# A change to a kernel

A Trainium2 kernel in raw Bass for eight cores. Each change is traced through the code before it is run; then its result is given, and at the end why.

## The reference

~~~python
import jax, jax.numpy as jnp
from jax import lax
import numpy as np
D_MODEL = 2048
BATCH = 4
SEQ = 2048
DEPTH = 1
CHUNK = 64
PLE_DIM = 256
EPS = 1e-6
MIX_A = D_MODEL // 2
CONV_GROUPS = 8
CONV_WIDTH = 3
MIX_B = D_MODEL // 2
GLA_HEADS = 4
GLA_DK_TOTAL = MIX_B // 2
GLA_DK = GLA_DK_TOTAL // GLA_HEADS
GLA_DV = MIX_B // GLA_HEADS
GLA_GATE_RANK = 16
GLA_TAU = 16.0
D_FF = ((8 * D_MODEL // 3 + 255) // 256) * 256
IN_SPLITS = (MIX_A, MIX_A, MIX_A,
             GLA_DK_TOTAL, GLA_DK_TOTAL, MIX_B, MIX_B, GLA_GATE_RANK,
             D_MODEL, D_MODEL)
IN_COLS = sum(IN_SPLITS)
kernel_name = "hybrid_shortconv_gla_gated_merge_block"
def rms_norm(x, gain):
    xf = x.astype(jnp.float32)
    y = xf * lax.rsqrt(jnp.mean(xf * xf, axis=-1, keepdims=True) + EPS)
    return (y * gain.astype(jnp.float32)).astype(x.dtype)
def short_conv_branch(u_x, u_b, u_c, conv_w, w_out):
    u = u_c * u_x
    y = lax.conv_general_dilated(
        u, conv_w[:, None, :].astype(u.dtype), window_strides=(1,),
        padding=[(CONV_WIDTH - 1, 0)],
        dimension_numbers=('NWC', 'WIO', 'NWC'),
        feature_group_count=MIX_A)
    return (u_b * y) @ w_out
def gla_branch(q, k, v, og, a_lr, w_alpha_up, b_alpha_up, head_gain, w_out):
    out_dtype = v.dtype
    bsz, seq = q.shape[0], q.shape[1]
    n = seq // CHUNK
    f32 = jnp.float32
    z = a_lr.astype(f32) @ w_alpha_up.astype(f32) + b_alpha_up.astype(f32)
    log_a = jax.nn.log_sigmoid(z) / GLA_TAU
    shp_k = (bsz, n, CHUNK, GLA_HEADS, GLA_DK)
    q = q.astype(f32).reshape(shp_k) * (GLA_DK ** -0.5)
    k = k.astype(f32).reshape(shp_k)
    v = v.astype(f32).reshape(bsz, n, CHUNK, GLA_HEADS, GLA_DV)
    b = jnp.cumsum(log_a.reshape(shp_k), axis=2)
    b_last = b[:, :, -1:]
    mid = b[:, :, CHUNK // 2:CHUNK // 2 + 1]
    a_fwd = jnp.einsum('bnthd,bnshd->bnhts', q * jnp.exp(b - mid), k * jnp.exp(mid - b))
    a_rev = jnp.einsum('bnthd,bnshd->bnhts', q * jnp.exp(mid - b), k * jnp.exp(b - mid))
    lower = jnp.tril(jnp.ones((CHUNK, CHUNK), dtype=bool))
    att = jnp.where(lower, a_fwd, a_rev)
    o_intra = jnp.einsum('bnhts,bnshv->bnthv', att, v)
    u_c = jnp.einsum('bnshd,bnshv->bnhdv', k * jnp.exp(b_last - b), v)
    decay = jnp.exp(b_last[:, :, 0])
    def step(state, inp):
        dec, upd = inp
        return dec[..., None] * state + upd, state
    s0 = jnp.zeros((bsz, GLA_HEADS, GLA_DK, GLA_DV), f32)
    _, s_in = lax.scan(step, s0, (jnp.moveaxis(decay, 1, 0), jnp.moveaxis(u_c, 1, 0)))
    s_in = jnp.moveaxis(s_in, 0, 1)
    o_inter = jnp.einsum('bnthd,bnhdv->bnthv', q * jnp.exp(b), s_in)
    o = (o_intra + o_inter).reshape(bsz, seq, GLA_HEADS, GLA_DV)
    o = o * lax.rsqrt(jnp.mean(o * o, axis=-1, keepdims=True) + EPS) * head_gain.astype(f32)
    o = o.reshape(bsz, seq, MIX_B) * jax.nn.silu(og.astype(f32))
    return o.astype(out_dtype) @ w_out
def setup_inputs(seed: int = 0) -> dict:
    key = jax.random.key(seed)
    ks = jax.random.split(key, 24)
    f32 = jnp.float32
    def nrm(k, shape, scale):
        return jax.random.normal(k, shape, f32) * scale
    def gain(k, dim):
        return 1.0 + 0.05 * jax.random.normal(k, (DEPTH, dim), f32)
    return {
        "x": nrm(ks[0], (BATCH, SEQ, D_MODEL), 1.0),
        "p": nrm(ks[1], (DEPTH, BATCH, SEQ, PLE_DIM), 1.0),
        "w_in": nrm(ks[2], (DEPTH, D_MODEL, IN_COLS), D_MODEL ** -0.5),
        "conv_w": nrm(ks[3], (DEPTH, CONV_WIDTH, MIX_A), CONV_WIDTH ** -0.5),
        "w_a_out": nrm(ks[4], (DEPTH, MIX_A, D_MODEL), MIX_A ** -0.5),
        "w_alpha_up": nrm(ks[5], (DEPTH, GLA_GATE_RANK, GLA_DK_TOTAL), GLA_GATE_RANK ** -0.5),
        "b_alpha_up": nrm(ks[6], (DEPTH, GLA_DK_TOTAL), 0.1),
        "gla_head_gain": gain(ks[7], GLA_DV),
        "w_b_out": nrm(ks[8], (DEPTH, MIX_B, D_MODEL), MIX_B ** -0.5),
        "w_mix_out": nrm(ks[9], (DEPTH, D_MODEL, D_MODEL), D_MODEL ** -0.5),
        "g_pre_mix": gain(ks[10], D_MODEL),
        "g_post_mix": gain(ks[11], D_MODEL),
        "g_pre_ffn": gain(ks[12], D_MODEL),
        "g_post_ffn": gain(ks[13], D_MODEL),
        "w_ff_gate": nrm(ks[14], (DEPTH, D_MODEL, D_FF), D_MODEL ** -0.5),
        "w_ff_up": nrm(ks[15], (DEPTH, D_MODEL, D_FF), D_MODEL ** -0.5),
        "w_ff_down": nrm(ks[16], (DEPTH, D_FF, D_MODEL), D_FF ** -0.5),
        "g_pre_ple": gain(ks[17], D_MODEL),
        "g_post_ple": gain(ks[18], D_MODEL),
        "w_ple_gate": nrm(ks[19], (DEPTH, D_MODEL, D_MODEL), D_MODEL ** -0.5),
        "w_ple_proj": nrm(ks[20], (DEPTH, PLE_DIM, D_MODEL), PLE_DIM ** -0.5),
    }
def reference(x, p, w_in, conv_w, w_a_out, w_alpha_up, b_alpha_up, gla_head_gain,
              w_b_out, w_mix_out, g_pre_mix, g_post_mix, g_pre_ffn, g_post_ffn,
              w_ff_gate, w_ff_up, w_ff_down, g_pre_ple, g_post_ple,
              w_ple_gate, w_ple_proj):
    split_idx = [int(c) for c in np.cumsum(IN_SPLITS)[:-1]]
    for i in range(DEPTH):
        h = rms_norm(x, g_pre_mix[i])
        proj = h @ w_in[i]
        (a_x, a_b, a_c, q, k, v, og, a_lr, gate_a, gate_b) = jnp.split(proj, split_idx, axis=-1)
        y_a = short_conv_branch(a_x, a_b, a_c, conv_w[i], w_a_out[i])
        y_b = gla_branch(q, k, v, og, a_lr, w_alpha_up[i], b_alpha_up[i],
                         gla_head_gain[i], w_b_out[i])
        mix = jax.nn.sigmoid(gate_a) * y_a + jax.nn.sigmoid(gate_b) * y_b
        x = x + rms_norm(mix @ w_mix_out[i], g_post_mix[i])
        h = rms_norm(x, g_pre_ffn[i])
        f = (jax.nn.silu(h @ w_ff_gate[i]) * (h @ w_ff_up[i])) @ w_ff_down[i]
        x = x + rms_norm(f, g_post_ffn[i])
        h = rms_norm(x, g_pre_ple[i])
        e = jax.nn.sigmoid(h @ w_ple_gate[i]) * (p[i] @ w_ple_proj[i])
        x = x + rms_norm(e, g_post_ple[i])
    return x
~~~

## The kernel

This version passes the check below. Parts that the changes do not touch are left out, as marked.

~~~python
import numpy as np
from contextlib import ExitStack
import ml_dtypes
import concourse.bass as bass
import concourse.mybir as mybir
from concourse.bass_utils import run_bass_kernel_spmd
F32 = mybir.dt.float32
BF16 = mybir.dt.bfloat16
AF = mybir.ActivationFunctionType
ALU = mybir.AluOpType
D = 2048
DFF = 5632
# ... lines 13 to 15 left out
QSCALE = 128 ** -0.5
TAU = 1.0 / 16.0
# ... lines 18 to 22 left out
class Buf:
    __slots__ = ("name", "w", "r", "base")
    def __init__(self, name, base=None):
        self.name = name
        self.w = {}
        self.r = {}
        self.base = dict(base) if base else {}
# ... lines 30 to 34 left out
class Eng:
    def __init__(self, name, sem):
        self.name = name
        self.sem = sem
        self.count = 0
        self.waited = {}
        self.prog = []
class Prog:
    def __init__(self, nc):
        self.nc = nc
        self.semcount = {}
        self.engs = {
            "pe": Eng("pe", "c_pe"),
            "act": Eng("act", "c_act"),
            "dve": Eng("dve", "c_dve"),
            "sp": Eng("sp", None),
            "pool": Eng("pool", None),
        }
        self.semnames = ["c_pe", "c_act", "c_dve"]
# ... lines 54 to 62 left out
    def _needs(self, E, reads, writes, partw):
# ... lines 64 to 74 left out
        for s, v in need.items():
            if E.name == "pe" and s == "c_pe":
                continue
            if E.waited.get(s, 0) < v:
                waits.append((s, v))
# ... lines 80 to 91 left out
    def emit(self, en, fn, reads=(), writes=(), partw=(), inc=True):
        E = self.engs[en]
        reads, writes, partw = self._flat(reads), self._flat(writes), self._flat(partw)
        if en != "pe":
            bank_r = [b for b in reads if b.name.startswith("bank")]
            if bank_r:
                reads = [b for b in reads if not b.name.startswith("bank")]
                writes = list(writes) + bank_r
        waits = self._needs(E, reads, writes, partw)
        if inc:
            E.count += 1
            ev = (E.sem, E.count)
            incs = [(E.sem, 1)]
        else:
            assert en == "pe"
            ev = (E.sem, E.count + 1)
            incs = []
        E.prog.append((waits, fn, incs))
        self._mark(ev, reads, writes, partw)
    def dma(self, en, sem, fn, reads=(), writes=(), partw=()):
        E = self.engs[en]
        if sem not in self.semcount:
            self.semcount[sem] = 0
            self.semnames.append(sem)
        reads, writes, partw = self._flat(reads), self._flat(writes), self._flat(partw)
# ... lines 117 to 119 left out
        E.prog.append((waits, fn, [(sem, 16)]))
        self._mark(ev, reads, writes, partw)
    def final_wait(self, en, sems):
        E = self.engs[en]
        waits = [(s, self.semcount[s]) for s in sems if self.semcount.get(s, 0) > 0]
        E.prog.append((waits, None, []))
# ... lines 126 to 147 left out
class Region:
    def __init__(self, lo, hi, ap, base):
        self.lo, self.hi, self.ap, self.base = lo, hi, ap, base
        self.bufs = []
# ... lines 152 to 155 left out
class Mem:
    def __init__(self, nc, nbytes):
        self.t = nc.alloc_sbuf_tensor("arena", [128, nbytes // 4], F32)
        self.free = [(0, nbytes)]
        self.past = []
# ... lines 161 to 172 left out
    def take(self, nbytes, dt=F32, pat=None, top=False, **kw):
        need = (nbytes + 63) // 64 * 64
        holes = sorted(self.free, reverse=top)
        for a, b in holes:
            if b - a >= need:
                lo = b - need if top else a
                self.free.remove((a, b))
                if lo > a:
                    self.free.append((a, lo))
                if lo + need < b:
                    self.free.append((lo + need, b))
                return Region(lo, lo + need, self.view(lo, nbytes, dt, pat, **kw), self.events(lo, lo + need))
        raise AssertionError(f"no room for {nbytes}: {sorted(self.free)}")
# ... lines 186 to 193 left out
    def drop(self, *regions):
        for r in regions:
            self.past.append((r.lo, r.hi, r.bufs))
            self.free.append((r.lo, r.hi))
        merged = []
        for a, b in sorted(self.free):
            if merged and merged[-1][1] == a:
                merged[-1] = (merged[-1][0], b)
            else:
                merged.append((a, b))
        self.free = merged
def build_program():
    nc = bass.Bass("TRN2", target_bir_lowering=False)
    P = Prog(nc)
# ... lines 208 to 216 left out
    w_v = din("w_v", [2, 128, 8192])
    w_og = din("w_og", [2, 128, 8192])
# ... lines 219 to 226 left out
    waug_d = din("waug", [33, 512])
    hg_d = din("hg", [1, 256])
    ident_d = din("ident", [128, 128], BF16)
    mfr_d = din("mfr", [128, 256], BF16)
    cm_d = din("cm", [128, 512])
    out_d = nc.dram_tensor("out", [NTOK, D], F32, kind="ExternalOutput").ap()
    x1_d = nc.dram_tensor("x1s", [NTOK, D], F32, kind="Internal").ap()
    M = Mem(nc, 212800)
    banks = [nc.alloc_psum_tensor(f"bank{i}", [128, 512], F32) for i in range(8)]
    bankbufs = [Buf(f"bank{i}") for i in range(8)]
    class Banks:
        def __init__(self, which):
            self.which = which
            self.n = 0
        def next(self):
            i = self.which[self.n % len(self.which)]
            self.n += 1
            return banks[i], bankbufs[i]
    every = Banks(list(range(8)))
    dense = Banks([0, 1, 2, 3])
    little = Banks([4, 5, 6, 7])
    def const(nbytes, dt=F32, pat=None, **kw):
        return M.take(nbytes, dt, pat, **kw).ap
    ident = const(256, BF16)
    gcol = const(192, F32, "p (a b) -> p a b", a=3)
    convw = const(96, F32, "p (a b) -> p a b", a=8)
    ones = const(64, F32)
    stats = const(8 * 4 * 4, F32, "p (a b) -> p a b", a=8)
    ssqp = const(8 * 4 * 4, F32, "p (a b) -> p a b", a=8)
    hstat = const(8 * 4 * 4, F32, "p (a b) -> p a b", a=8)
    nbt = const(64, F32)
    rpost = const(64, F32)
    uh = const(64, F32)
    hTh = const(16 * 2 * 2, BF16, "p (k t) -> p k t", k=16)
    ring_lo = M.take(RING).lo
    B0 = ring_lo + RING
    gla_r = M.take(1024 + 2048 + 2048 + 512)
    hgb, waug, cmask = [M.view(gla_r.lo + a, b, F32) for a, b in ((0, 1024), (1024, 2048), (3072, 2048))]
    mfr = M.view(gla_r.lo + 5120, 512, BF16, "p (a b) -> p a b", a=2)
    cb = gla_r.buf("consts")
# ... lines 267 to 269 left out
    hstb = [Buf(f"hst{i}") for i in range(8)]
# ... lines 271 to 276 left out
    def wload(src):
        n = src.shape[-1]
        nbytes = (n * 2 + 63) // 64 * 64
        if ring["at"] + nbytes > RING:
            ring["at"] = 0
        lo, hi = ring["at"], ring["at"] + nbytes
        ring["at"] = hi
        base = {}
        kept = []
        for a, b, x in ring["live"]:
            if a < hi and lo < b:
                merge(base, x.all_events())
            else:
                kept.append((a, b, x))
        buf = Buf("w", base)
        ring["live"] = kept + [(lo, hi, buf)]
        flat = M.view(ring_lo + lo, n * 2, BF16)
        j = ring["n"] % len(wsems)
        ring["n"] += 1
        P.dma("pool", f"w{j}", lambda e: e.dma_start(out=flat, in_=src, max_dma_last_dim=8192), writes=[buf, wsems[j]])
        return flat, buf
    def wfixed(region, name, src):
        b = region.buf(name)
        P.dma("pool", f"wf_{name}", lambda e: e.dma_start(out=region.ap, in_=src, max_dma_last_dim=8192), writes=[b])
        return b
    def k3(flat, k):
        return flat.rearrange("p (k c) -> p k c", k=k)
    def act(out, in_, func, reads, writes=(), partw=(), **kw):
        P.emit("act", lambda e: e.activation(out=out, in_=in_, func=func, **kw), reads=reads, writes=writes, partw=partw)
    def tt(out, in0, in1, op, reads, writes=(), partw=()):
        P.emit("dve", lambda e: e.tensor_tensor(out=out, in0=in0, in1=in1, op=op), reads=reads, writes=writes, partw=partw)
    def stt(out, in0, scalar, in1, op0, op1, reads, writes=(), partw=()):
        P.emit("dve", lambda e: e.scalar_tensor_tensor(out=out, in0=in0, scalar=scalar, in1=in1, op0=op0, op1=op1), reads=reads, writes=writes, partw=partw)
    def mm(out_ap, bb, pairs, reads, first=True, start=True, stop=True):
        n = len(pairs)
        for j, (l, r) in enumerate(pairs):
            P.emit("pe", lambda e, l=l, r=r, j=j: e.matmul(out_ap, lhsT=l, rhs=r, start=(start and j == 0), stop=(stop and j == n - 1)),
                   reads=reads if j == 0 else (), writes=[bb] if (j == 0 and first) else (),
                   partw=[bb] if (j == 0 and not first) else (), inc=(j == n - 1))
    def transposes(bk, bb, ins, reads):
        ptv = bk[:, :].bitcast(BF16)
        n = len(ins)
        for j, a in enumerate(ins):
            P.emit("pe", lambda e, j=j, a=a: e.transpose(out=ptv[:, j * 128:(j + 1) * 128], in_=a, identity=ident),
                   reads=list(reads) + [cb] if j == 0 else (), writes=[bb] if j == 0 else (), inc=(j == n - 1))
        return ptv
    def rstd_ops(st, sb, n):
        act(st[:, 1:2], st[:, 0:1], AF.Ln, [sb], [sb], scale=1.0 / n, bias=EPS)
        act(st[:, 2:3], st[:, 1:2], AF.Exp, [sb], [sb], scale=-0.5)
    for dst, src in [(ident, ident_d), (gcol, gcol_d.rearrange("p (a b) -> p a b", a=3)),
                     (mfr, mfr_d.rearrange("p (a b) -> p a b", a=2)),
                     (convw, convw_d.rearrange("p (a b) -> p a b", a=8)),
                     (waug[0:33, :], waug_d), (cmask, cm_d)]:
# ... lines 330 to 333 left out
    class Stage:
        def __init__(self, name, n, nbytes, dt):
            self.regs = [M.take(nbytes, dt) for _ in range(n)]
            self.bufs = [r.buf(f"{name}{j}") for j, r in enumerate(self.regs)]
            self.name = name
            self.n = 0
        def next(self):
            j = self.n % len(self.regs)
            self.n += 1
            return j, self.regs[j].ap, self.bufs[j]
        def drop(self):
            M.drop(*self.regs)
    def load_tile(stage, src, row, reads=()):
# ... lines 347 to 357 left out
        for half in range(2):
# ... lines 359 to 363 left out
        for ptv, bb, half in tps:
# ... lines 365 to 399 left out
    for n, i in enumerate(order):
        nxt = order[n + 1] if n < 7 else None
# ... lines 402 to 412 left out
    def alr(half, hTx, hTxb):
        ts = slice(half * 512, (half + 1) * 512)
        bk, bb = dense.next()
        mm(bk[0:16, :], bb, [(wal[:, k, :], hTx[:, k, ts]) for k in range(16)], [walb, hTxb[half * 4:half * 4 + 4]])
        act(aug[0:16, ts], bk[0:16, :], AF.Copy, [bb], [augb[half]])
    def softplus(half, h, pool, sp, spb):
        bk, bb = pool.next()
        mm(bk[:, :], bb, [(waug[0:33, h * 128:(h + 1) * 128], aug[0:33, half * 512:(half + 1) * 512])], [augb[half], cb])
        act(sp, bk[:, :], AF.Exp, [bb], [spb], scale=-1.0)
        act(sp, sp, AF.Ln, [spb], [spb], bias=1.0)
    def scan(out, data0, data1, reads, writes):
        P.emit("dve", lambda e: e.tensor_tensor_scan(out=out, data0=data0, data1=data1, initial=0.0, op0=ALU.mult, op1=ALU.add),
               reads=reads, writes=writes)
# ... lines 426 to 429 left out
    def prefix_half(half, n0, between):
        alr(half, hTp, hTpb)
        def decay(h):
            sp, spb = ep_r[h % 2].ap, epb[h % 2]
            C, Cb = ep_r[2 + h % 4].ap, epb[2 + h % 4]
# ... lines 435 to 442 left out
        def flip(h):
            bk, bb = little.next()
            kdT = kdT_r[h % 2].ap
            ptv = transposes(bk, bb, [kdT[:, i * 128:(i + 1) * 128] for i in range(4)], [kdTb[h % 2]])
            act(kdp[:, half * 4:half * 4 + 4, h * 128:(h + 1) * 128], ptv[:, 0:512].rearrange("p (i t) -> p i t", i=4), AF.Copy,
# ... lines 448 to 450 left out
        for h in range(4):
            bk, bb = dense.next()
            mm(bk[:, :], bb, [(wk[:, k, h * 128:(h + 1) * 128], hTp[:, k, half * 512:(half + 1) * 512]) for k in range(16)],
# ... lines 454 to 456 left out
            tt(kdT_r[h % 2].ap, bk[:, :], ep_r[2 + h % 4].ap, ALU.mult, [bb, epb[2 + h % 4]], [kdTb[h % 2]])
# ... lines 458 to 461 left out
    def between_b(h):
# ... lines 463 to 470 left out
        norm_ev(norm_tp(little, xnp[i].ap, xnpb[i]), 0, hTp[:, :, i * 128:(i + 1) * 128], hTpb[i])
    prefix_half(1, 4, between_b)
    P.emit("dve", lambda e: e.tensor_copy(out=hTh, in_=hTp[:, :, 1022:1024]), reads=[hTpb[7]], writes=[hThb])
# ... lines 474 to 477 left out
    def o_prep(i):
        _, xn, xnb = xn_own.next()
# ... lines 480 to 489 left out
    GT_r = M.take(16384, BF16, "p (c d) -> p c d", c=16)
    GT = GT_r.ap
    GTb = GT_r.buf("GT")
    o_prep(0)
    for c in range(16):
        bk, bb = dense.next()
        mm(bk[:, :], bb, [(xnp[i].ap[:, c * 128:(c + 1) * 128], kdp[:, i, :]) for i in order],
           [[xnpb[i] for i in order], [kdpb[i] for i in order]])
        act(GT[:, c, :], bk[:, :], AF.Copy, [bb], partw=[GTb], scale=gcol[:, 0, c:c + 1])
        if c % 2 == 1:
# ... lines 500 to 502 left out
            norm_ev(norm_tp(little, *own[i][1]), 0, hT[:, :, i * 128:(i + 1) * 128], hTb[i])
            if i + 3 < 8:
                o_load(i + 3)
    M.drop(*xnp, kdp_r, *ep_r, *kdT_r)
    xn_own.drop()
    xst.drop()
    wq_r = M.take(16384, BF16)
    wqb = wfixed(wq_r, "wq", w_q)
    wq = k3(wq_r.ap, 16)
    S_r = M.take(4096, F32, "p (h v) -> p h v", h=4)
    S = S_r.ap
    Sb = [S_r.buf(f"S{h}") for h in range(4)]
    ubT_r = M.take_at(B0 + 122880, 16384, BF16, "p (k t) -> p k t", k=8)
    ubT = ubT_r.ap
    ubTb = ubT_r.buf("ubT")
    kd_r = [M.take(2048, BF16, "p (i c) -> p i c", i=4) for _ in range(2)]
    kdb = [[r.buf(f"kd{j}{h}") for h in range(2)] for j, r in enumerate(kd_r)]
    v_r = [M.take(4096, BF16, "p (i c) -> p i c", i=4) for _ in range(2)]
# ... lines 521 to 527 stand in the diff
    kT_r = [M.take(1024, BF16) for _ in range(2)]
    kTb = [r.buf(f"kT{j}") for j, r in enumerate(kT_r)]
    sbf_r = [M.take(512, BF16) for _ in range(6)]
    sbfb = [r.buf(f"sbf{j}") for j, r in enumerate(sbf_r)]
    ubt_r = [M.take(1024, BF16) for _ in range(4)]
# ... lines 533 to 591 stand in the diff
            _, Ek, Er, Ef = [r.ap for r in E_r]
            tt(kT_r[hh].ap, bk[:, :], Ek, ALU.mult, [bb, Eb_[1]], [kTb[hh]])
            tt(kf, bk[:, :], Er, ALU.mult, [bb, Eb_[2]], [bb_[2]])
            tt(kr, bk[:, :], Ef, ALU.mult, [bb, Eb_[3]], [bb_[3]])
        def k_flip(self, hh):
            bk, bb = little.next()
            ptv = transposes(bk, bb, [kT_r[hh].ap[:, i * 128:(i + 1) * 128] for i in range(4)], [kTb[hh]])
            act(kd_r[self.j].ap[:, :, hh * 128:(hh + 1) * 128], ptv[:, 0:512].rearrange("p (i t) -> p i t", i=4), AF.Copy,
                [bb], [kdb[self.j][hh]])
        def v_block(self, i):
            bk, bb = dense.next()
            c0 = self.half * 512 + i * 128
            wv, wvb = self.wv
            mm(bk[:, :], bb, [(hT[:, k, c0:c0 + 128], wv[:, k, :]) for k in range(16)], [wvb, self.hb[i]])
            act(v_r[self.j].ap[:, i, :], bk[:, :], AF.Copy, [bb], [vb[self.j][i]])
        def og_block(self, i):
            bk, bb = dense.next()
            c0 = self.half * 512 + i * 128
            wo, wob = self.wo
            sg = SO_r[i].ap
            mm(bk[:, :], bb, [(hT[:, k, c0:c0 + 128], wo[:, k, :]) for k in range(16)], [wob, self.hb[i]])
            act(sg, bk[:, :], AF.Exp, [bb], [SOb[i]], scale=-1.0)
            act(sg, sg, AF.Ln, [SOb[i]], [SOb[i]], bias=1.0)
            act(sg, sg, AF.Exp, [SOb[i]], [SOb[i]], scale=-1.0)
            tt(sg, bk[:, :], sg, ALU.mult, [bb, SOb[i]], [SOb[i]])
# ... lines 617 to 626 stand in the diff
            us = []
            for hf in range(2):
                bu, bbu = little.next()
                rows = slice(hf * 64, (hf + 1) * 64)
                mm(bu[:, 0:256], bbu, [(kd_r[self.j].ap[rows, i, hh * 128:(hh + 1) * 128], v_r[self.j].ap[rows, i, hh * 256:(hh + 1) * 256])],
# ... lines 632 to 661 stand in the diff
            bk, bb = little.next()
# ... lines 663 to 725 stand in the diff
    uab = ua_r.buf("ua")
    ux_r = [M.take(2048, F32) for _ in range(2)]
    uxb = [r.buf(f"ux{j}") for j, r in enumerate(ux_r)]
    u_r = [M.take(514 * 4, F32) for _ in range(2)]
    ub_ = [r.buf(f"u{j}") for j, r in enumerate(u_r)]
    y_r = [M.take(2048, F32) for _ in range(2)]
    yb = [r.buf(f"y{j}") for j, r in enumerate(y_r)]
    hal_r = M.take(64, F32)
    halb = hal_r.buf("hal")
    for cc in range(8):
        flat, wb = wload(w_conv[cc])
        wx, wbb, wc = [k3(flat[:, j * 2048:(j + 1) * 2048], 16) for j in range(3)]
        for half in range(2):
            ts = slice(half * 512, (half + 1) * 512)
            hb = hTb[half * 4:half * 4 + 4]
            q = half
            u, y, ux = u_r[q].ap, y_r[q].ap, ux_r[q].ap
            bkx, bbx = dense.next()
            mm(bkx[:, :], bbx, [(wx[:, k, :], hT[:, k, ts]) for k in range(16)], [wb, hb])
            act(ux, bkx[:, :], AF.Copy, [bbx], [uxb[q]])
            run_small()
            if half == 0:
                bkh, bbh = little.next()
                mm(bkh[:, 0:2], bbh, [(wx[:, k, :], hTh[:, k, :]) for k in range(16)], [wb, hThb])
                mm(bkh[:, 2:4], bbh, [(wc[:, k, :], hTh[:, k, :]) for k in range(16)], [wb, hThb], first=False)
                act(hal_r.ap[:, 0:2], bkh[:, 0:2], AF.Copy, [bbh], [halb])
                tt(u[:, 0:2], bkh[:, 2:4], hal_r.ap[:, 0:2], ALU.mult, [bbh, halb], [ub_[q]])
            else:
                P.emit("dve", lambda e, u=u, o=u_r[0].ap: e.tensor_copy(out=u[:, 0:2], in_=o[:, 512:514]), reads=[ub_[0]], writes=[ub_[q]])
            bkc, bbc = dense.next()
            mm(bkc[:, :], bbc, [(wc[:, k, :], hT[:, k, ts]) for k in range(16)], [wb, hb])
            tt(u[:, 2:514], bkc[:, :], ux, ALU.mult, [bbc, uxb[q]], partw=[ub_[q]])
            run_small()
            bkb, bbb = dense.next()
            mm(bkb[:, :], bbb, [(wbb[:, k, :], hT[:, k, ts]) for k in range(16)], [wb, hb])
            P.emit("dve", lambda e, u=u, y=y, cc=cc: e.tensor_scalar(out=y, in0=u[:, 0:512], scalar1=convw[:, cc, 0:1], scalar2=None, op0=ALU.mult),
                   reads=[ub_[q], cb], writes=[yb[q]])
            for j in (1, 2):
# ... lines 764 to 771 stand in the diff
    mixT = mix_r.ap
    mixb = [mix_r.buf("mix0"), mix_r.buf("mix1")]
    sga_r = [M.take(2048, F32) for _ in range(2)]
    sgab = [r.buf(f"sga{j}") for j, r in enumerate(sga_r)]
    sgc_r = [M.take(2048, F32) for _ in range(2)]
    sgcb = [r.buf(f"sgc{j}") for j, r in enumerate(sgc_r)]
    for dc in range(16):
        flat, wb = wload(w_gate[dc])
        wa = k3(flat[:, 0:1024], 8)
        wga = k3(flat[:, 1024:3072], 16)
        wbo = k3(flat[:, 3072:4096], 8)
        wgb = k3(flat[:, 4096:6144], 16)
        for half in range(2):
            ts = slice(half * 512, (half + 1) * 512)
            hb = hTb[half * 4:half * 4 + 4]
            sga, sgc = sga_r[half].ap, sgc_r[half].ap
            bga, bbga = every.next()
            mm(bga[:, :], bbga, [(wga[:, k, :], hT[:, k, ts]) for k in range(16)], [wb, hb])
            act(sga, bga[:, :], AF.Sigmoid, [bbga], [sgab[half]])
            bgb, bbgb = every.next()
            mm(bgb[:, :], bbgb, [(wgb[:, k, :], hT[:, k, ts]) for k in range(16)], [wb, hb])
            act(sgc, bgb[:, :], AF.Sigmoid, [bbgb], [sgcb[half]])
            bya, bbya = every.next()
            mm(bya[:, :], bbya, [(wa[:, k, :], ua[:, k, ts]) for k in range(8)], [wb, uab])
            tt(sga, bya[:, :], sga, ALU.mult, [bbya, sgab[half]], [sgab[half]])
            byb, bbyb = every.next()
            mm(byb[:, :], bbyb, [(wbo[:, k, :], ubT[:, k, ts]) for k in range(8)], [wb, ubTb])
            tt(sgc, byb[:, :], sgc, ALU.mult, [bbyb, sgcb[half]], [sgcb[half]])
            tt(mixT[:, dc, ts], sga, sgc, ALU.add, [sgab[half], sgcb[half]], partw=[mixb[half]])
    M.drop(hT_r, ua_r, ubT_r, *sga_r, *sgc_r)
    def at(lo, nbytes, dt=F32, pat=None, **kw):
# ... lines 803 to 813 left out
    gbs_b = [r.buf(f"gbs{j}") for j, r in enumerate(gbs_r)]
    def gain(j, cbk):
        ap, b = gbs_r[cbk].ap, gbs_b[cbk]
        P.dma("sp", f"ldg{cbk}", lambda e: e.dma_start(out=ap, in_=gpost_d[j, cbk * 512:(cbk + 1) * 512].partition_broadcast(128)), writes=[b])
    x1b = [Buf(f"x1d{i}") for i in range(8)]
    class Post:
        def __init__(self, parts, whole, spill, gi, hTn, hTnb, xn, xnb, pool, after_add):
            self.parts, self.whole, self.spill = parts, whole, spill
            self.gi, self.hTn, self.hTnb, self.xn, self.xnb = gi, hTn, hTnb, xn, xnb
            self.pool, self.after_add = pool, after_add
        def one(self, j):
            if j < 8:
                st = stats[:, j, :]
                P.emit("dve", lambda e: e.reduce_sum(out=st[:, 0:1], in_=ssqp[:, j, :], axis=mybir.AxisListType.X), reads=[ssqpb[j]], writes=[stb[j]])
                act(st[:, 1:2], st[:, 0:1], AF.Ln, [stb[j]], [stb[j]], scale=1.0 / D, bias=EPS)
                act(rpost[:, j:j + 1], st[:, 1:2], AF.Exp, [stb[j]], [rpostb[j]], scale=-0.5)
            if 1 <= j <= 8:
                i = j - 1
                t, tb = self.whole(i)
                xn, xnb = self.xn[i % 2], self.xnb[i % 2]
                norm_stat(i, t, tb, xn, xnb)
                act(xn[:, 0:1024], t[:, 0:1024], AF.Copy, [tb, stb[i]], [xnb], scale=stats[:, i, 2:3])
        def two(self, j):
            if 2 <= j <= 9:
                i = j - 2
                norm_ev(norm_tp(self.pool, self.xn[i % 2], self.xnb[i % 2]), self.gi, self.hTn[i], self.hTnb[i])
            if j < 8:
                for out, m, x, rds, wr in self.parts(j):
                    stt(out, m, rpost[:, j:j + 1], x, ALU.mult, ALU.add, [rpostb[j]] + rds, wr)
                if self.spill is not None:
                    done, doneb = self.whole(j)
                    P.dma("sp", f"spill{j}", lambda e: e.dma_start(out=self.spill[j * 128:(j + 1) * 128, :], in_=done), reads=[doneb], writes=[x1b[j]])
                self.after_add(j)
            if 1 <= j <= 8:
                u, ub = self.whole(j - 1)
                xn, xnb = self.xn[(j - 1) % 2], self.xnb[(j - 1) % 2]
                P.emit("dve", lambda e: e.tensor_scalar(out=xn[:, 1024:2048], in0=u[:, 1024:2048], scalar1=stats[:, j - 1, 2:3], scalar2=None, op0=ALU.mult),
                       reads=[ub, stb[j - 1]], partw=[xnb])
# ... lines 852 to 884 left out
    for cbk, tiles in ((0, range(8)), (1, range(8)), (2, range(4)), (3, range(4)), (2, range(4, 8)), (3, range(4, 8))):
        if cbk not in mixw:
            flat, wb = wload(w_mix[cbk])
            mixw[cbk] = (k3(flat, 16), wb)
        wv_, wb = mixw[cbk]
# ... lines 890 to 911 left out
    def ff_up(w, wb, fc, half, between=None):
        wg, wu = k3(w[:, 0:2048], 16), k3(w[:, 2048:4096], 16)
        ts = slice(half * 512, (half + 1) * 512)
# ... lines 915 to 922 left out
        bu, bbu = every.next()
# ... lines 924 to 927 left out
    first = []
# ... lines 929 to 949 left out
        bk, bb = every.next()
        ptv = transposes(bk, bb, [pbf[j].ap[:, 0:128], pbf[j].ap[:, 128:256]], [pbfb[j]])
        act(pT[:, :, i * 128:(i + 1) * 128], ptv[:, 0:256].rearrange("p (k t) -> p k t", k=2), AF.Copy, [bb], partw=[pTb])
    for fc in range(4, 44):
        w, wb = wload(w_ffu[fc])
        for half in range(2):
# ... lines 956 to 970 left out
    def down(cbk, part, i, bk, bb):
        wv_, wb = fdw[(cbk, part)]
        mm(bk[:, :], bb, [(hid[part * 11 + k][:, i * 128:(i + 1) * 128], wv_[:, k, :]) for k in range(11)],
           [wb, hidb[part * 11][i // 4], hidb[part * 11 + 10][i // 4]], first=(part == 0), start=(part == 0), stop=(part == 3))
    def fd_load(cbk, part):
        flat, wb = wload(w_fd[cbk][:, part * 5632:(part + 1) * 5632])
# ... lines 977 to 1049 left out
    def ple_part(s, c0, c1):
        flat, wb = wload(w_ple[s][:, c0 * 512:c1 * 512])
# ... lines 1052 to 1058 left out
    def ple_mm(i, s):
        ts = slice(i * 128, (i + 1) * 128)
# ... lines 1061 to 1063 left out
        for cols, wb in ple[s]:
# ... lines 1065 to 1080 left out
    def ple_front(i, s, table):
        bp, bbp, bg, bbg = ple_mm(i, s)
        sg, sb_ = sgs[len(done) % len(sgs)]
# ... lines 1084 to 1086 left out
    def ple_back(n):
        i, s, sg, sb_ = done[n]
        act(jk, sg, AF.Square, [sb_], [jkb], [ssqpb[i]], accum_out=ssqp[:, i, s:s + 1])
# ... lines 1090 to 1100 left out
    def finish(i, c0, c1):
        r = stats[:, i, 2:3]
        _, _, sg, sb_ = done[24 + i]
# ... lines 1104 to 1147 left out
    for c0, c1 in ((0, 768), (768, 1536), (1536, 2048)):
        finish(7, c0, c1)
        store(7, c0, c1)
    P.final_wait("sp", [f"stx{i}" for i in range(8)])
# ... lines 1152 to 1163 left out
def make_in_maps(inputs):
# ... lines 1165 to 1179 left out
    blk = lambda m, c0, nc_: m[:, c0:c0 + nc_].reshape(-1, 128, nc_).transpose(1, 0, 2).reshape(128, -1)
    cat = lambda *parts: np.concatenate(parts, axis=1)
    pack = lambda blocks: np.ascontiguousarray(np.stack(blocks, axis=0))
    one = lambda a: np.ascontiguousarray(a)
# ... lines 1184 to 1200 left out
        b, half = c // 2, c % 2
# ... lines 1202 to 1213 left out
        b, half = c // 2, c % 2
        out[b, half * NTOK:(half + 1) * NTOK] = np.asarray(res.results[c]["out"], dtype=np.float32)
    return out
~~~

## The check

Each version is built for the chip and then run in the instruction-level simulator with its race detector on. The run must end, and the outputs must be finite and agree with the reference within bounds. A version can fail by a data race, a semaphore race, a deadlock, NaN or inf, wrong values, a read of memory that it has not written, or a refusal by the build. The simulator fills memory that was never written with NaN and refuses most reads of bytes that still belong to an earlier tile.

## Change 1, to the kernel above

~~~diff
--- before.py
+++ after.py
@@ -521,7 +521,7 @@
     vb = [[r.buf(f"v{j}{i}") for i in range(4)] for j, r in enumerate(v_r)]
     SO_r = [M.take(2048, F32) for _ in range(4)]
     SOb = [r.buf(f"so{j}") for j, r in enumerate(SO_r)]
-    QK_r = [[M.take(1024, BF16) for _ in range(6)] for _ in range(3)]
+    QK_r = [[M.take(1024, BF16) for _ in range(5)] for _ in range(4)]
     QKb = [[r.buf(f"qk{j}{n}") for n, r in enumerate(rs)] for j, rs in enumerate(QK_r)]
     E_r = [M.take(2048, F32) for _ in range(4)]
     Eb_ = [r.buf(f"E{j}") for j, r in enumerate(E_r)]
@@ -533,59 +533,68 @@
     ubtb = [r.buf(f"ubt{j}") for j, r in enumerate(ubt_r)]
     atm_r = [M.take(512, BF16, "p (a b) -> p a b", a=2) for _ in range(2)]
     atmb = [r.buf(f"atm{j}") for j, r in enumerate(atm_r)]
-    atT_r = [M.take(256, BF16) for _ in range(2)]
+    atT_r = [M.take(256, BF16) for _ in range(3)]
     atTb = [r.buf(f"atT{j}") for j, r in enumerate(atT_r)]
     on_r = M.take(1024, F32)
     onb = on_r.buf("on")
     jk_r = M.take(512, BF16)
     jkb = jk_r.buf("jk")
-    for j in range(3):
-        for n in (4, 5):
-            P.emit("dve", lambda e, a=QK_r[j][n].ap: e.memset(a, 0.0), writes=[QKb[j][n]])
     alr(0, hT, hTb)
     alr(1, hT, hTb)
     def chunks(a):
         return a.rearrange("p (c t) -> p c t", c=8)
-    def eprep(half, h):
-        (C, K_, R_, F_), (Cb, Kb, Rb, Fb) = [r.ap for r in E_r], Eb_
-        softplus(half, h, little, K_, Kb)
-        scan(C, cmask, K_, [cb, Kb], [Cb])
-        Cv = chunks(C)
-        tt(chunks(R_), Cv, Cv[:, :, 32:33].to_broadcast([128, 8, 64]), ALU.subtract, [Cb], [Rb])
-        tt(chunks(K_), Cv, Cv[:, :, 63:64].to_broadcast([128, 8, 64]), ALU.subtract, [Cb], [Kb])
-        act(F_, R_, AF.Exp, [Rb], [Fb], scale=-TAU)
-        act(R_, R_, AF.Exp, [Rb], [Rb], scale=TAU)
-        act(K_, K_, AF.Exp, [Kb], [Kb], scale=TAU)
-        act(C, C, AF.Exp, [Cb], [Cb], scale=-TAU)
+    class Decay:
+        def __init__(self, n, hh):
+            pair, self.half = n // 2, n % 2
+            self.h = pair * 2 + hh
+            j = dec_n["n"] % 4
+            dec_n["n"] += 1
+            self.out, self.outb = dec_r[j].ap[:, 0:8], dec_bufs[j]
+            dec_of[(pair, self.half, hh)], decs[(pair, self.half, hh)] = self.out, self.outb
+        def one(self):
+            softplus(self.half, self.h, little, E_r[1].ap, Eb_[1])
+        def two(self):
+            (C, K_, R_, _), (Cb, Kb, Rb, _) = [r.ap for r in E_r], Eb_
+            scan(C, cmask, K_, [cb, Kb], [Cb])
+            Cv = chunks(C)
+            tt(chunks(R_), Cv, Cv[:, :, 32:33].to_broadcast([128, 8, 64]), ALU.subtract, [Cb], [Rb])
+            tt(chunks(K_), Cv, Cv[:, :, 63:64].to_broadcast([128, 8, 64]), ALU.subtract, [Cb], [Kb])
+        def three(self):
+            (C, K_, R_, F_), (Cb, Kb, Rb, Fb) = [r.ap for r in E_r], Eb_
+            act(F_, R_, AF.Exp, [Rb], [Fb], scale=-TAU)
+            act(R_, R_, AF.Exp, [Rb], [Rb], scale=TAU)
+            act(K_, K_, AF.Exp, [Kb], [Kb], scale=TAU)
+            act(C, C, AF.Exp, [Cb], [Cb], scale=-TAU)
+        def four(self):
+            P.emit("dve", lambda e: e.tensor_copy(out=self.out, in_=chunks(E_r[0].ap)[:, :, 63]), reads=[Eb_[0]], writes=[self.outb])
     qk_n = {"n": 0}
     sbf_n = {"n": 0}
     class Step:
         def __init__(self, n):
-            self.pair, self.half = n // 2, n % 2
+            self.n, self.pair, self.half = n, n // 2, n % 2
             self.j = n % 2
             self.sets = {}
             self.sb = {}
+            self.ob = {}
             self.ts = slice(self.half * 512, (self.half + 1) * 512)
             self.hb = hTb[self.half * 4:self.half * 4 + 4]
         def q_block(self, hh):
             h = self.pair * 2 + hh
-            s_ = qk_n["n"] % 3
+            s_ = qk_n["n"] % 4
             qk_n["n"] += 1
             self.sets[hh] = s_
-            qf, qr, _, _, qA, qB = [r.ap for r in QK_r[s_]]
+            qf, qr, _, _, qe = [r.ap for r in QK_r[s_]]
             bb_ = QKb[s_]
             bk, bb = dense.next()
             mm(bk[:, :], bb, [(wq[:, k, h * 128:(h + 1) * 128], hT[:, k, self.ts]) for k in range(16)], [wqb, self.hb])
             Eb, _, Er, Ef = [r.ap for r in E_r]
             stt(qf, bk[:, :], QSCALE, Ef, ALU.mult, ALU.mult, [bb, Eb_[3]], [bb_[0]])
             stt(qr, bk[:, :], QSCALE, Er, ALU.mult, ALU.mult, [bb, Eb_[2]], [bb_[1]])
-            for par, o, n in ((0, qA, 4), (1, qB, 5)):
-                sel = lambda a, par=par: a.rearrange("p (i a t) -> p i a t", i=4, a=2)[:, :, par, :]
-                stt(sel(o), sel(bk[:, :]), QSCALE, sel(Eb), ALU.mult, ALU.mult, [bb, Eb_[0]], [bb_[n]])
+            stt(qe, bk[:, :], QSCALE, Eb, ALU.mult, ALU.mult, [bb, Eb_[0]], [bb_[4]])
         def k_block(self, hh):
             h = self.pair * 2 + hh
             s_ = self.sets[hh]
-            _, _, kf, kr, _, _ = [r.ap for r in QK_r[s_]]
+            _, _, kf, kr, _ = [r.ap for r in QK_r[s_]]
             bb_ = QKb[s_]
             bk, bb = dense.next()
             mm(bk[:, :], bb, [(wk[:, k, h * 128:(h + 1) * 128], hT[:, k, self.ts]) for k in range(16)], [wkb, self.hb])
@@ -617,10 +626,10 @@
         def near(self, hh, i):
             h = self.pair * 2 + hh
             s_ = self.sets[hh]
-            qf, qr, kf, kr, _, _ = [r.ap for r in QK_r[s_]]
+            qf, qr, kf, kr, _ = [r.ap for r in QK_r[s_]]
             qkb = QKb[s_]
             ts = slice(i * 128, (i + 1) * 128)
-            a_ = i % 2
+            a_, t_ = i % 2, self.unit(hh, i) % 3
             bk, bb = little.next()
             mm(bk[:, 0:128], bb, [(kf[:, ts], qf[:, ts])], [qkb[2], qkb[0]])
             mm(bk[:, 128:256], bb, [(kr[:, ts], qr[:, ts])], [qkb[3], qkb[1]], first=False)
@@ -632,30 +641,37 @@
                    [kdb[self.j][hh], vb[self.j][i]])
                 us.append((bu, bbu))
             tt(atm_r[a_].ap, bk[:, 0:256].rearrange("p (a b) -> p a b", a=2), mfr, ALU.mult, [bb, cb], [atmb[a_]])
-            tt(atT_r[a_].ap, atm_r[a_].ap[:, 0, :], atm_r[a_].ap[:, 1, :], ALU.add, [atmb[a_]], [atTb[a_]])
             for hf in range(2):
                 c = 2 * i + hf
                 n = sbf_n["n"] % 6
                 sbf_n["n"] += 1
-                act(sbf_r[n].ap, S[:, h, :], AF.Copy, [Sb[h]], [sbfb[n]])
+                P.emit("dve", lambda e, n=n: e.tensor_copy(out=sbf_r[n].ap, in_=S[:, h, :]), reads=[Sb[h]], writes=[sbfb[n]])
                 self.sb[(hh, i, hf)] = n
                 bu, bbu = us[hf]
                 stt(S[:, h, :], S[:, h, :], dec_of[(self.pair, self.half, hh)][:, c:c + 1], bu[:, 0:256], ALU.mult, ALU.add,
                     [bbu, Sb[h], decs[(self.pair, self.half, hh)]], [Sb[h]])
+                if hf == 0:
+                    tt(atT_r[t_].ap, atm_r[a_].ap[:, 0, :], atm_r[a_].ap[:, 1, :], ALU.add, [atmb[a_]], [atTb[t_]])
+        def unit(self, hh, i):
+            return self.n * 8 + hh * 4 + i
         def far(self, hh, i):
-            h = self.pair * 2 + hh
             s_ = self.sets[hh]
-            qA, qB = QK_r[s_][4].ap, QK_r[s_][5].ap
-            qkb = QKb[s_]
-            ts = slice(i * 128, (i + 1) * 128)
+            qe = QK_r[s_][4].ap
+            t_ = self.unit(hh, i) % 3
             n0, n1 = self.sb[(hh, i, 0)], self.sb[(hh, i, 1)]
             bk, bb = little.next()
-            mm(bk[:, 0:256], bb, [(atT_r[i % 2].ap, v_r[self.j].ap[:, i, hh * 256:(hh + 1) * 256]),
-                                  (qA[:, ts], sbf_r[n0].ap), (qB[:, ts], sbf_r[n1].ap)],
-               [atTb[i % 2], vb[self.j][i], qkb[4], qkb[5], sbfb[n0], sbfb[n1]])
+            self.ob[(hh, i)] = (bk, bb)
+            mm(bk[:, 0:256], bb, [(atT_r[t_].ap, v_r[self.j].ap[:, i, hh * 256:(hh + 1) * 256])],
+               [atTb[t_], vb[self.j][i], QKb[s_][4], sbfb[n0], sbfb[n1]], stop=False)
+            for hf, n in ((0, n0), (1, n1)):
+                t0 = i * 128 + hf * 64
+                mm(bk[hf * 64:(hf + 1) * 64, 0:256], bb, [(qe[:, t0:t0 + 64], sbf_r[n].ap)], [sbfb[n]], first=False, start=False)
             hs, hb_ = hstat[:, hh * 4 + i, :], hstb[hh * 4 + i]
             act(jk_r.ap, bk[:, 0:256], AF.Square, [bb], [jkb, hb_], accum_out=hs[:, 0:1])
             rstd_ops(hs, hb_, 256)
+        def gated(self, hh, i):
+            bk, bb = self.ob[(hh, i)]
+            hs, hb_ = hstat[:, hh * 4 + i, :], hstb[hh * 4 + i]
             stt(on_r.ap, bk[:, 0:256], hs[:, 2:3], hgb, ALU.mult, ALU.mult, [bb, hb_, cb], [onb])
             tt(ubt_r[i].ap[:, hh * 256:(hh + 1) * 256], on_r.ap, SO_r[i].ap[:, hh * 256:(hh + 1) * 256], ALU.mult, [onb, SOb[i]], [ubtb[i]] if hh == 0 else (), [ubtb[i]] if hh else ())
         def out_flip(self, i):
@@ -663,63 +679,78 @@
             ptv = transposes(bk, bb, [ubt_r[i].ap[:, j * 128:(j + 1) * 128] for j in range(4)], [ubtb[i]])
             c0 = self.half * 512 + i * 128
             act(ubT[:, self.pair * 4:self.pair * 4 + 4, c0:c0 + 128], ptv[:, 0:512].rearrange("p (k t) -> p k t", k=4), AF.Copy, [bb], partw=[ubTb])
-        def small(self):
-            out = []
-            units = [(hh, i) for hh in range(2) for i in range(4)]
-            for n, (hh, i) in enumerate(units):
-                def go(n=n, hh=hh, i=i):
-                    self.near(hh, i)
-                    if n > 0:
-                        self.far(*units[n - 1])
-                    if n >= 6:
-                        self.out_flip(n - 6)
-                out.append(go)
-            out.append(lambda: (self.far(1, 3), self.out_flip(2)))
-            out.append(lambda: self.out_flip(3))
-            return out
     dec_of, decs = {}, {}
     dec_r = [M.take(64, F32) for _ in range(4)]
     dec_bufs = [r.buf(f"decr{j}") for j, r in enumerate(dec_r)]
     dec_n = {"n": 0}
-    def eprep_for(n, hh):
-        pair, half = n // 2, n % 2
-        j = dec_n["n"] % 4
-        dec_n["n"] += 1
-        dec_of[(pair, half, hh)] = dec_r[j].ap[:, 0:8]
-        decs[(pair, half, hh)] = dec_bufs[j]
-        eprep(half, pair * 2 + hh)
-        P.emit("dve", lambda e, o=dec_r[j].ap[:, 0:8]: e.tensor_copy(out=o, in_=chunks(E_r[0].ap)[:, :, 63]), reads=[Eb_[0]], writes=[dec_bufs[j]])
+    then = {}
+    slot = {"n": 0}
+    def after(n, f):
+        then.setdefault(n, []).append(f)
+    def run_small():
+        for f in then.pop(slot["n"], ()):
+            f()
+        slot["n"] += 1
     steps = [Step(n) for n in range(4)]
-    pending = []
-    def run_small():
-        if pending:
-            pending.pop(0)()
-    wvs = {}
-    eprep_for(0, 0)
+    decays = [Decay(n // 2, n % 2) for n in range(8)]
+    wv_of, wo_of = {}, {}
+    def load_v(pair):
+        flat, wb = wload(w_v[pair])
+        wv_of[pair] = (k3(flat, 16), wb)
+    def load_o(pair):
+        flat, wb = wload(w_og[pair])
+        wo_of[pair] = (k3(flat, 16), wb)
+    def seed(pair):
+        wv, wvb = wv_of[pair]
+        for h in (pair * 2, pair * 2 + 1):
+            bk, bb = dense.next()
+            c0 = (h % 2) * 256
+            mm(bk[:, 0:256], bb, [(GT[:, c, h * 128:(h + 1) * 128], wv[:, c, c0:c0 + 256]) for c in range(16)], [GTb, wvb])
+            act(S[:, h, :], bk[:, 0:256], AF.Copy, [bb], [Sb[h]])
+    load_v(0)
+    load_o(0)
+    for f in (decays[0].one, decays[0].two, decays[0].three, decays[0].four):
+        f()
     for n, stp in enumerate(steps):
-        if stp.half == 0:
-            flat, wb = wload(w_v[stp.pair])
-            wvs[stp.pair] = [(k3(flat, 16), wb)]
-            wv, wvb = wvs[stp.pair][0]
-            flat, wb = wload(w_og[stp.pair])
-            wvs[stp.pair].append((k3(flat, 16), wb))
-        stp.wv, stp.wo = wvs[stp.pair]
-        seq = [lambda: stp.q_block(0), lambda: stp.k_block(0), lambda: (eprep_for(n, 1), stp.v_block(0)), lambda: (stp.k_flip(0), stp.v_block(1)),
-               lambda: stp.v_block(2), lambda: stp.q_block(1), lambda: stp.k_block(1)]
-        seq += [lambda: (eprep_for(n + 1, 0) if n < 3 else None, stp.v_block(3)), lambda: (stp.k_flip(1), stp.og_block(0))]
-        seq += [lambda i=i: stp.og_block(i) for i in range(1, 4)]
-        for b, blk in enumerate(seq):
+        stp.wv, stp.wo = wv_of[stp.pair], wo_of.get(stp.pair)
+        og = [lambda i=i, p=steps[n - 1]: p.og_block(i) for i in range(4)] if n > 0 else []
+        blocks = [lambda: stp.q_block(0), lambda: stp.k_block(0)] + og[0:3] + [lambda: stp.v_block(0)] * (n == 0)
+        blocks += [lambda: stp.v_block(1)] * (n == 0) + [lambda: stp.q_block(1), lambda: stp.k_block(1)] + og[3:4]
+        blocks += [lambda i=i: stp.v_block(i) for i in range(2 if n == 0 else 0, 4)]
+        g0 = slot["n"]
+        q1 = g0 + (4 if n == 0 else 5)
+        nxt = g0 + len(blocks)
+        d1 = decays[2 * n + 1]
+        for g, f in ((q1 - 4, d1.one), (q1 - 3, d1.two), (q1 - 2, d1.three), (q1 - 1, d1.four), (g0 + 3, lambda p=stp: p.k_flip(0)), (q1 + 3, lambda p=stp: p.k_flip(1))):
+            after(g, f)
+        if n < 3:
+            d0 = decays[2 * n + 2]
+            for g, f in ((nxt - 5, d0.one), (nxt - 4, d0.two), (nxt - 3, d0.three), (nxt - 2, d0.four)):
+                after(max(g, q1 + 1), f)
+        for u, (hh, i) in enumerate([(hh, i) for hh in range(2) for i in range(4)]):
+            g = nxt + 2 + u
+            after(g + 3, lambda p=stp, a=hh, i=i: p.gated(a, i))
+            if hh == 1:
+                after(g + 4, lambda p=stp, i=i: p.out_flip(i))
+            after(g + 2, lambda p=stp, a=hh, i=i: p.far(a, i))
+            after(g, lambda p=stp, a=hh, i=i: p.near(a, i))
+        for blk in blocks:
             blk()
             run_small()
         if stp.half == 0:
-            for h in (stp.pair * 2, stp.pair * 2 + 1):
-                bk, bb = dense.next()
-                c0 = (h % 2) * 256
-                mm(bk[:, 0:256], bb, [(GT[:, c, h * 128:(h + 1) * 128], wv[:, c, c0:c0 + 256]) for c in range(16)], [GTb, wvb])
-                act(S[:, h, :], bk[:, 0:256], AF.Copy, [bb], [Sb[h]])
-        while pending:
+            seed(stp.pair)
+            if stp.pair == 0:
+                pass
+        if n == 1:
+            load_v(1)
+        if n == 2:
+            load_o(1)
+            steps[2].wo = steps[3].wo = wo_of[1]
+    for i in range(4):
+        if i == 3:
             run_small()
-        pending = stp.small()
+        steps[3].og_block(i)
+        run_small()
     M.drop(wk_r, wal_r, wq_r, GT_r, aug_r)
     ua_r = M.take_at(B0 + 5632, 16384, BF16, "p (k t) -> p k t", k=8)
     ua = ua_r.ap
@@ -764,8 +795,7 @@
                 stt(y, u[:, j:j + 512], convw[:, cc, j:j + 1], y, ALU.mult, ALU.add, [ub_[q], cb, yb[q]], [yb[q]])
             tt(ua[:, cc, ts], bkb[:, :], y, ALU.mult, [bbb, yb[q]], partw=[uab])
             run_small()
-    while pending:
-        run_small()
+    assert not then, then
     M.drop(gla_r, S_r, *kd_r, *v_r, *SO_r, *[r for rs in QK_r for r in rs], *E_r, *kT_r, *sbf_r, *ubt_r, *atm_r, *atT_r, on_r, jk_r, *dec_r)
     M.drop(*ux_r, *u_r, *y_r, hal_r)
     mix_r = M.take_at(B0 + 90112, 32768, BF16, "p (k t) -> p k t", k=16)
~~~

### Trace

1. Hunks in order.
 - QK_r: 3 sets of 6 tiles become 4 sets of 5 (18 to 20 tiles of 1024 bytes).
 - atT_r: 2 tiles become 3. The memsets of tiles 4 and 5 go.
 - `eprep` becomes class `Decay` with parts one to four over the single set E_r[0..3].
 - Step: `n`, `ob`, set index `% 4`, and one full tile `qe` in place of qA and qB.
 - near: atT index `unit % 3`; the sbf copy moves from ACT to DVE; the atT add sits after the first state update.
 - far: one 128-row matmul plus two 64-row matmuls; the gating moves to a new `gated`, which uses the PSUM bank saved in `self.ob`.
 - `small`, `pending` and `eprep_for` go. `then`, `slot` and `after` schedule work by slot number, the og blocks run one step late, and the weight loads and seeds move.
 - The tail loop runs step 3's og blocks. An assert follows the conv loop.

2. Space. Growth is 2 × 1024 + 256 = 2304 bytes per partition. Lines that fix RING and several takes are left out, so no total can be formed.

3. Do the memsets need to stay? They cleared the unwritten halves of qA and qB. `stt(qe, bk[:, :], QSCALE, Eb, ...)` writes all 512 columns, so nothing unwritten is read. Closed.

4. far's accumulation. The first matmul has start=True over partitions 0 to 127, columns 0:256, stop=False. The next two have start=False and write rows 0:64 and 64:128. By the Trainium skill (PSUM), the first one sets the bits in all four quadrants, so the later ones add. Output starts 0 and 64 are legal column tile positions. ACT's Square waits on the tracked PE events, and DVE's read of the bank waits on the tracked ACT events that follow. Closed.

5. qe is listed as read only on the first of the three matmuls. Can its overwrite beat the other two? The rewrite is the q_block two steps later. Its stt waits on the event of a later PE matmul, and matmuls complete in program order (the Trainium skill, TensorE). Closed.

6. Slot arithmetic. Step 0's blocks are q0, k0, v0, v1, q1, k1, v2, v3: 8 blocks, slots 0 to 7. Later steps have q0, k0, og0, og1, og2, q1, k1, og3, v0 to v3: 12 blocks. So g0 is 0, 8, 20, 32 and the end is 44. Each slot runs after its block: `blk()` then `run_small()`.

7. Is E_r free when d1.one runs? `q1 = g0 + (4 if n == 0 else 5)`, and d1.one sits at q1-4. For n = 1, that is slot g0+1, after k_block(0): correct. For n = 0, q1 = 4, so d1.one sits at slot 0, after q_block(0) and before k_block(0).
 `softplus(self.half, self.h, little, E_r[1].ap, Eb_[1])` then writes head 1's softplus into E_r[1]. k_block(0) afterwards does `tt(kT_r[hh].ap, bk[:, :], Ek, ALU.mult, ...)` with Ek = E_r[1]. It should be head 0's exp(TAU·(C − C_last)), which decays[0].three put there. Buf tracking orders the two accesses, so there is no race: the value is simply the wrong one.
 kT feeds k_flip, kd and the state updates of head 0 in step 0, and S carries this on into step 1. Finite, wrong.

8. d0 for the next step. n = 0: max(g, 5) gives slots 5, 5, 5, 6, appended in order one to four, after k_block(1) of slot 5. n > 0: first at g0+7, after k_block(1) at g0+6. These close; the fault in step 7 is only d1 of step 0.

9. The banks of far, now held across a slot. far takes a bank from `little` (4 banks, cyclic) and stores it in `self.ob`; gated reads it one slot later. How many `little.next()` calls come between? Let r count slots from the start of the next step. Unit u has near at r = 2+u, far at 4+u, gated at 5+u, and out_flip (hh 1 only) at 6+u. Within a slot, earlier registrations come first: out_flip(u-4), gated(u-3), far(u-2), near(u), then the next step's k_flip and decay parts.
 First trip: far(0) at r = 4 takes bank x, then near(2) takes x+1, x+2, x+3. gated(0) at r = 5 comes first in its slot. Safe with no bank to spare.

10. Middle trips, step 0's units during step 1.
 - r = 7: far(3) takes x, near(5) the other three, then d0.one (nxt-5 = g0+7) calls softplus with `little`, whose next bank is x again. Its matmul waits for far's Square, overwrites all 512 columns, and gated(3) at r = 8 reads head pre-activations.
 - r = 8: far(4), near(6), then k_flip(1) at q1+3 = g0+8 takes far(4)'s bank. Its transposes fill 512 bf16 columns, which is exactly the 256 fp32 columns that gated(4) reads at r = 9.
 - r = 9: far(5), near(7). At r = 10 out_flip for u = 4 is first in its slot, takes far(5)'s bank, and gated(5) follows it.
 `writes=[bb]` lets the overwrite go once the tracked Square reader is done, and the gated read is ordered after the new write. So this is neither a race nor a deadlock; the data is wrong.
 Last trip: far(6) at r = 10 is followed by no near of the step, and out_flip at r = 11 takes x+1, so gated(6) keeps its data.

11. Could these give NaN? The softplus pre-activations are finite fp32. The transposed bf16 words reread as fp32 take their exponent from a finite bf16, so they are finite.

12. Other rotations.
 - atT: far(u-2) precedes near(u), so three slots suffice.
 - sbf: six tiles hold three units, and the far that frees two is emitted before near refills them.
 - SO_r: og_block(3) at r = 7 precedes gated(0,3) at r = 8, and the next step rewrites SO_r[i] after gated(1,i).
 - v_r and kd_r: last read at r = 11 and r = 9, next written from r = 12 on.
 - QK sets: last read by far(7) at r = 11, rewritten at r = 12 or later.
 - seed(1) runs before slot 32; near of step 2 begins at 34, and step 1's last near is slot 29. Each closes.

13. Weight loads. steps[3].wo is assigned after step 2, before the tail. load_v(1) is issued while w_og[0] is still needed by step 1's og blocks during step 2; whether the ring keeps those bytes depends on RING, which is left out. Undecided and not needed.

14. Tail. Slots 44 to 48 run with the og blocks, and the conv loop adds 48 more. The last scheduled item is out_flip at 46+7+4 = 57, so `assert not then, then` holds.

15. Weighing. Two faults are certain on every schedule, since both lie in emission order: E_r[1] overwritten before k_block(0) of step 0, and banks of far reused before gated reads them. The second replaces whole gated attention tiles for several units of a step, far beyond rounding. All synchronisation stays derived from tracked buffers, so the run should end. The remaining doubt is an unseen space refusal. The forecast is finite wrong values.

Verdict before the run: it gives wrong values (chance of passing: 2 in 100).

### Result

The version gave wrong values.

~~~text
output 0 (4, 2048, 2048): relative error 2.108e-01 (under 2e-2 is asked for); farthest at (1, 0, 1114): -3.26962947845459 for 0.4038965702056885
~~~

## Trying a fix

Steps 7, 9 and 10 found both faults: the relative error 2.108e-01 fits `E_r[1]` replaced before `k_block(0)`, and `self.ob` banks reused before `gated`. The message alone cannot apportion -3.26962947845459 against 0.4038965702056885 at (1, 0, 1114). Step-0 decay must follow `k_block(0)`; each bank must survive until `gated`.

~~~diff
--- before.py
+++ after.py
@@ -660,5 +660,5 @@
             t_ = self.unit(hh, i) % 3
             n0, n1 = self.sb[(hh, i, 0)], self.sb[(hh, i, 1)]
-            bk, bb = little.next()
+            bk, bb = dense.next()
             self.ob[(hh, i)] = (bk, bb)
             mm(bk[:, 0:256], bb, [(atT_r[t_].ap, v_r[self.j].ap[:, i, hh * 256:(hh + 1) * 256])],
@@ -723,5 +723,5 @@
         d1 = decays[2 * n + 1]
         for g, f in ((q1 - 4, d1.one), (q1 - 3, d1.two), (q1 - 2, d1.three), (q1 - 1, d1.four), (g0 + 3, lambda p=stp: p.k_flip(0)), (q1 + 3, lambda p=stp: p.k_flip(1))):
-            after(g, f)
+            after(max(g, g0 + 1), f)
         if n < 3:
             d0 = decays[2 * n + 2]
~~~

Step 0 now runs `d1` at slots 1, 1, 2, 3, between `k_block(0)` and `q_block(1)`. From `far` to `gated`, `dense` hands out one bank, or three across `seed(1)`, so its four banks suffice; `near` and the flips stay on `little`. The conv loop also takes one per slot. No SBUF is added. The doubt left is the weight ring, whose size is not printed, or another fault that the wrong values hid. Chance of passing: 88 in 100.

The patched version passed the check.

The pass confirms that the two patched lines together remove the wrong values; neither line was run alone, and the version was not run on a chip. The patch cures the fault. It gives up part of the spread in step 0, where `d1.one` and `d1.two` now share slot 1, and the split between the pools, since a later `dense` block can wait for `gated`. The printed lines show no other place to mend.

## Why change 1 failed

The rule comes from the code: `Buf` tracking orders accesses in emission order and does not know which value a later reader expects.

Before the change, `far` itself emitted the gated read, before any further `little.next()`, and `eprep_for(n, 1)` was emitted after `k_block(0)`. How the error splits between the faults was not run. Both faults are in the emitted instruction order, so a chip would compute wrong values too.

The trace in hindsight. The forecast was right. Steps 7, 9 and 10 decided it, and they hold.

Recounted: slots 0, 8, 20, 32, 44; growth 2304 bytes; last `out_flip` at 57.

One collision was missed. In the tail, the first halo matmul `bkh, bbh = little.next()` is emitted after slot 49 (r=5), behind `far` of unit 1 and `near` of unit 3 of step 3. It overwrites columns 0 to 3 of that bank before `gated` at slot 50. The patched version closes this too, since `far` no longer takes its bank from `little`.

The result settles step 2's space doubt and step 15's "unseen space refusal", since the version ran. Step 13 rests on left-out RING. The patched version leaves `load_v(1)` where it was and passes, so those loads do no harm that the check sees.

To carry over. When a change lets a PSUM result from a rotating bank pool be read one slot later, count every `next()` on that pool in emission order up to that read, including the other helpers that share it. When a prologue step has fewer blocks, work out its slot numbers separately.
